# A change to a kernel

A Trainium2 kernel in raw Bass. Each change is traced through the code before it is run; then its result is given, and at the end why.

## The inputs

From the reference program:

~~~python
D_MODEL = 1024
BATCH = 1
SEQ = 128
DEPTH = 2
DEC_BATCH = 1
DEC_SEQ = 512
PAST_LEN = 256
GRID_W = 64
D_MIX = D_MODEL
N_DIFF_HEADS = 4
DIFF_HEAD_DIM = 64
DIFF_V_DIM = 2 * DIFF_HEAD_DIM
D_DIFF_QK = N_DIFF_HEADS * 2 * DIFF_HEAD_DIM
D_DIFF = N_DIFF_HEADS * DIFF_V_DIM
N_MLA_HEADS = 4
MLA_NOPE_DIM = 64
MLA_ROPE_DIM = 32
MLA_V_DIM = 128
Q_LORA = 256
KV_LORA = 128
D_MLA = N_MLA_HEADS * MLA_V_DIM
D_IN_PROJ = 2 * D_DIFF_QK + D_DIFF + Q_LORA + KV_LORA + MLA_ROPE_DIM
D_FF = 2816
N_EXPERTS = 8
TOP_K = 2
D_FF_EXPERT = 1408
N_DENSE = (DEPTH + 1) // 2
N_MOE = DEPTH // 2
ROPE_THETA = 10000.0
RMS_EPS = 1e-6
Q_BLOCK = 128
kernel_name = "hymba_diffmla_diffusion_step"
~~~

The reference program's inputs, by name, type and shape:

~~~text
x_prompt: float32 [1, 128, 1024]
x_sample: float32 [1, 512, 1024]
cache_diff_k: float32 [1, 2, 256, 4, 128]
cache_diff_v: float32 [1, 2, 256, 4, 128]
cache_mla_ckv: float32 [1, 2, 256, 128]
cache_mla_krope: float32 [1, 2, 256, 32]
c: float32 [1, 1024]
c_ctx: float32 [1024]
w_ada: float32 [2, 1024, 6144]
b_ada: float32 [2, 6144]
norm_mix_g: float32 [2, 1024]
norm_ffn_g: float32 [2, 1024]
w_in: float32 [2, 1024, 1952]
mla_q_norm_g: float32 [2, 256]
mla_kv_norm_g: float32 [2, 128]
w_uq: float32 [2, 256, 384]
w_uk: float32 [2, 128, 256]
w_uv: float32 [2, 128, 512]
diff_lq1: float32 [2, 64]
diff_lk1: float32 [2, 64]
diff_lq2: float32 [2, 64]
diff_lk2: float32 [2, 64]
diff_subln_g: float32 [2, 128]
w_o: float32 [2, 1024, 1024]
w_gate: float32 [1, 1024, 2816]
w_up: float32 [1, 1024, 2816]
w_down: float32 [1, 2816, 1024]
router: float32 [1, 1024, 8]
moe_w_gate: float32 [1, 8, 1024, 1408]
moe_w_up: float32 [1, 8, 1024, 1408]
moe_w_down: float32 [1, 8, 1408, 1024]
final_norm_g: float32 [1024]
~~~

## The kernel

This version passes the check below. Parts that the changes do not touch are left out, as marked.

~~~python
import math
from contextlib import ExitStack
import numpy as np
import concourse.bass as bass
from concourse import mybir
P = 128
D_MODEL, KC = 1024, 8
N_LAT, N_PROMPT = 512, 128
T = N_LAT + N_PROMPT
TX = T + 2
TT = T // P
PAST = 256
# ... lines 13 to 16 left out
HEADS, HD = 4, 64
QL, KVL, ROPE, NOPE = 256, 128, 32, 64
MQK = NOPE + ROPE
D_FF, FC = 2816, 22
NE, D_FFE, FCE = 8, 1408, 11
SLOTS = 17
GRID_W, THETA, EPS = 64, 10000.0, 1e-6
# ... lines 24 to 31 left out
SUBS_KEPT, SUB_F = 2, 1024
TH = T // 2
# ... lines 34 to 114 left out
def plan():
    main, aux = {}, {}
    main_freed, aux_freed = [], []
    def m(label, sem, val):
        main[label] = len(main_freed)
        main_freed.append((sem, val))
    def left_out():
        main[("left out", len(main_freed))] = len(main_freed)
        main_freed.append(main_freed[-3])
# ... lines 124 to 130 left out
    for l in range(DEPTH):
# ... lines 132 to 152 left out
        while len(main_freed) % 3:
            left_out()
# ... lines 155 to 164 left out
        while len(main_freed) % 3 != 1:
            left_out()
        for d in range(KC):
            m(("o", l, d), "x_upd", (24 if l else 0) + d + 1)
        if l == 0:
            x(("norm", l, "ffn"), "var_ready", 4 * l + 4)
# ... lines 171 to 176 left out
        else:
            x(("logits",), "logits_out", 1)
            m(("token_sq",), "var_ready", 4 * l + 4)
            m(("token_logits",), "lg_ready", 1)
# ... lines 181 to 192 stand in the diff
    return main, aux, main_freed, aux_freed
MAIN, AUX, MAIN_FREED, AUX_FREED = plan()
NO_PRODUCT = {n for label, n in MAIN.items() if label[0] in ("left out", "prompt_scores", "ada0", "kr")}
NOT_COUNTED = {n for label, n in AUX.items() if label[0] in ("ada0", "logits") or label[-1] in ("ckv", "cq")}
def products(label):
    n = MAIN[label]
    return 1 + next(k for k in range(n) if n - 1 - k not in NO_PRODUCT)
# ... lines 200 to 205 left out
    def add(label, piece, ks, cs, group, sem="main_done"):
        labels.append(label)
        value = {"main_done": MAIN, "aux_done": AUX}[sem][group] + 1 if sem != "down_first" else group
# ... lines 209 to 217 left out
        for half in range(2):
# ... lines 219 to 266 left out
def build(nc, d):
# ... lines 268 to 285 left out
    with ctx:
        def sb(name, shape, dt=f32):
            return ctx.enter_context(nc.sbuf_tensor(name, shape, dt))
# ... lines 289 to 293 left out
        vecs = sb("vecs", [P, NV])
        mod = sb("mod", [P, DEPTH, 48, 2])
        gain = sb("gain", [P, DEPTH, 2, KC, 2])
        cond = sb("cond", [P, KC, 2])
        lam_in = sb("lam_in", [HD, DEPTH, 2, 2])
        lam_prod = sb("lam_prod", [HD, DEPTH, 2])
        lam_e = sb("lam_e", [P, DEPTH, 2])
        neg_lam = sb("neg_lam", [P, DEPTH])
        subg = sb("subg", [P, DEPTH])
        early_place = (nc.sbuf_base + 31) // 32 * 32
        cos_d, sin_d = sb("cos_d", [P, N_LAT]), sb("sin_d", [P, N_LAT])
        cos_m, sin_m = sb("cos_m", [P, N_LAT]), sb("sin_m", [P, N_LAT])
        ident, ones, before = sb("ident", [P, P]), sb("ones", [P, P]), sb("before", [P, P])
        small = sb("small", [P, 64 + 5 + SLOTS + 32])
# ... lines 308 to 310 left out
        group_sum = small[:, 69 + SLOTS:101 + SLOTS]
        sq_place = (nc.sbuf_base + 31) // 32 * 32
        sq = sb("sq", [P, 2, T])
        rb = sb("rb", [P, T])
        stat = sb("stat", [P, ITEMS, 7])
        cond32 = sb("cond32", [P, KC, 32])
        silu = sb("silu", [P, 2, KC])
        prompt_tok = sb("prompt_tok", [P, HEADS, P])
        ada_rows_t = sq[:, :, 0:512]
        router_w = sb("router_w", [P, KC, NE])
        lg = sb("lg", [P, TT, NE])
        rt = sb("rt", [P, 8, TT, NE])
        rv = sb("rv", [P, 12, TT])
# ... lines 324 to 330 stand in the diff
        token_i = nc.alloc_sbuf_tensor_at("token_i", [P, TT, P], i32, offset=sq_place + 4 * T)
        SMALL_W = 2 * 384 + 256 + 512 + KC * ROPE + T
        ATT = 4 * NKEY + 4 * T + 4 * NKEY + NKEY + 2 * T + NKEY + 4 * LAT_KEYS + 2 * LAT_KEYS
        AR = ATT + 2 * 512 + RING * RING_F + SMALL_W + KC * TX + 2 * SUBS_KEPT * SUB_F
        HT = KC * TX
        zone_at = (nc.sbuf_base + 31) // 32 * 32
        zone = sb("zone", [P, HT + AR])
# ... lines 338 to 418 left out
        xg = zone[:, xg_at:xg_at + HT].rearrange("p (k n) -> p k n", k=KC)
        shift_row = [zone[:, small_at + c * D_MODEL:small_at + (c + 1) * D_MODEL] for c in range(2)]
        logits_t = zone[:, HT + sub_at + SUBS_KEPT * SUB_F:HT + sub_at + SUBS_KEPT * SUB_F + TX]
# ... lines 422 to 424 left out
        onehot = rb[:].rearrange("p (t n) -> p t n", t=TT)
        token_rstd, router32 = rv[:, 11], cond32[:, :, 0:NE]
# ... lines 427 to 445 left out
        ps = ctx.enter_context(nc.psum_tensor("ps", [P, 8 * 512], f32))
# ... lines 447 to 464 left out
        main_done, aux_done = sem("main_done"), sem("aux_done")
        cond_ready, lam_exp, lam_prod_ready, mod_ready = sem("cond_ready"), sem("lam_exp"), sem("lam_prod_ready"), sem("mod_ready")
        mod_late, mod_rows, mods_in = sem("mod_late"), sem("mod_rows"), [sem(f"mods_in{i}") for i in range(2)]
        ada_rows, late_rows, groups_done = sem("ada_rows"), sem("late_rows"), sem("groups_done")
# ... lines 469 to 471 left out
        var_ready, std_ready, xn_ready, h_ready = sem("var_ready"), sem("std_ready"), sem("xn_ready"), sem("h_ready")
# ... lines 473 to 488 left out
        htok_scaled, htok_ready, first_shifted = sem("htok_scaled"), sem("htok_ready"), sem("first_shifted")
# ... lines 490 to 492 left out
        logits_out, onehot_ready = sem("logits_out"), sem("onehot_ready")
        first_zero = sem("first_zero")
        rows_done = sem("rows_done")
# ... lines 496 to 508 left out
        X_FIRST = 3
# ... lines 510 to 579 left out
        def _(sp):
# ... lines 581 to 586 left out
            sp.dma_start(ident[:], d["ident"]).then_inc(small_in, 16)
# ... lines 588 to 682 left out
        def _(pool):
            steps_done = [0]
            def link(ins):
                steps_done[0] += 1
                ins.then_inc(pool_step, 1)
                pool.wait_ge(pool_step, steps_done[0])
            nc.gpsimd.memset(cond32[:], 0.0).then_inc(cond_zero, 1)
            nc.gpsimd.memset(ones[:], 1.0).then_inc(ones_ready, 1)
            nc.gpsimd.memset(eps_t[:], EPS).then_inc(ones_ready, 1)
# ... lines 692 to 737 left out
            for t in range(SHIFT_EARLY):
                pool.wait_ge(htok_scaled, t + 1)
# ... lines 740 to 758 left out
            pool.drain().then_inc(y_left, 1)
            pool.wait_ge(weights_ready, 1)
            rows, in_last, local, keep, step = rv[:, 1:3], rw[:, 0:2], rw[:, 2:4], rw[:, 4:6], rw[:, 6:9]
# ... lines 762 to 770 left out
            pool.drain().then_inc(row_at_ready, 1)
# ... lines 772 to 775 left out
            pool.drain().then_inc(hot_ready, 1)
# ... lines 777 to 800 left out
        def _(act):
            act.wait_ge(cond_gates, 16)
            act.wait_ge(cond_zero, 1)
            nc.scalar.activation(cond32[:, :, 0:2], cond[:], ACT.Silu).then_inc(cond_ready, 1)
# ... lines 805 to 813 left out
            def root(v, row=rb):
                act.wait_ge(var_ready, v)
                nc.scalar.activation(row[:, 0:T], row[:, 0:T], ACT.Sqrt).then_inc(std_ready, 1)
            def sub_hi_part(q):
# ... lines 818 to 821 left out
                nc.scalar.activation(sub_of(HI, q), raw_w, ACT.Copy).then_inc(t_hi, 1)
            def modulate(n, l, which, split=True, ks=range(KC)):
                for k in ks:
                    act.wait_ge(xn_ready, 8 * n + k + 1)
                    s0 = 0 if which == 0 else 24
                    for c, (a, b) in enumerate(((0, N_LAT), (N_LAT, T))):
                        ins = nc.scalar.activation(h_t[:, k, a:b], h_t[:, k, a:b], ACT.Identity,
                                                   bias=mod[:, l, s0 + k, c:c + 1],
                                                   scale=gain[:, l, which, k, c:c + 1])
                    ins.then_inc(h_ready, 1)
                    if split:
                        act.wait_ge(h_ready, 8 * n + k + 1)
                        nc.scalar.activation(h_hi[:, k, 0:T], h_t[:, k, :], ACT.Copy).then_inc(h_hi_ready, 1)
            def raw_item(l, r):
# ... lines 836 to 840 left out
                nc.scalar.activation(halves(raw[:, n % 2, :]), main_halves(("rope", l, r)),
                                     ACT.Copy, scale=1.0 if r < 4 else -D_SCALE).then_inc(raw_ready, 1)
            def query_raw(l):
# ... lines 844 to 846 left out
                nc.scalar.activation(raw_m, main_pair(("rope", l, 8)), ACT.Copy, scale=-M_SCALE).then_inc(raw_ready, 1)
# ... lines 848 to 854 left out
            for l in range(DEPTH):
                q = SUB_AT[("lora", l, 0)]
                if l == 0:
# ... lines 858 to 860 left out
                    act.wait_ge(var_ready, 1)
                    nc.scalar.activation(token_rstd, token_rstd, ACT.Sqrt).then_inc(std_ready, 1)
# ... lines 863 to 891 left out
                for g in range(0 if l else 3):
# ... lines 893 to 896 left out
                    nc.scalar.activation(halves(lora_raw[:, g, :]), src, ACT.Copy).then_inc(lora_ready, 1)
# ... lines 898 to 903 left out
                act.wait_ge(groups_done, 4 * (l + 1))
                nc.scalar.activation(halves(kr_raw), main_halves(("kr", l)), ACT.Copy).then_inc(kr_copied, 1)
# ... lines 906 to 933 left out
                def attention(f, between, ahead=lambda i: None):
# ... lines 935 to 954 left out
                    def values_out(i):
# ... lines 956 to 959 left out
                        if f == 0:
                            nh = len(heads)
                            nc.scalar.activation(d_tok[:, qt, heads[0]:heads[0] + nh, :],
                                                 ps[:, o:o + nh * P].rearrange("p (h n) -> p h n", h=nh), ACT.Copy).then_inc(pv_evac, 1)
# ... lines 964 to 969 left out
                        for n, h in enumerate(heads):
                            ins = nc.scalar.activation(m_out(qt)[:, h, :], ps[:, o + P * n:o + P * n + P], ACT.Copy,
                                                       scale=stat[:, HEADS * qt + h, 4:5])
# ... lines 973 to 980 left out
                    def turned(i):
                        nt, o = 6 if item(f, i)[2] else len(item(f, i)[1]), turned_at(f, i)
                        nc.scalar.activation(pt_buf[:, i % 2, 0:nt, :], ps[:, o:o + nt * P].rearrange("p (k n) -> p k n", k=nt),
                                             ACT.Copy).then_inc(pt_ready, 1)
                    exps(0)
                    for i in range(N_ITEMS):
# ... lines 987 to 990 left out
                        if f and i == 0:
                            nc.scalar.activation(stat[:, :, 5], stat[:, :, 5], ACT.Sqrt).then_inc(hstd_ready, 1)
# ... lines 993 to 1012 left out
                for n in (1, 2):
                    m, (v0, v1) = MAIN[("uv", l, n)], UV_TILES[n]
                    act.wait_ge(main_done, m + 1)
                    nc.scalar.activation(v_n[:, v0:v1, :], ps[:, 1024 * (m % 3):1024 * (m % 3) + 512 * (v1 - v0)].rearrange(
                        "p (t n) -> p t n", n=512), ACT.Copy).then_inc(vm_ready, 1)
# ... lines 1018 to 1024 left out
                def turned_hi(f, tt, n):
                    act.wait_ge(o_turned, N_TURN * l + n + 1)
                    nc.scalar.activation(h_hi[:, 4 * f:4 * f + 4, tt * P:(tt + 1) * P],
                                         ps[:, O_AT:O_AT + 512].rearrange("p (h n) -> p h n", h=4), ACT.Copy,
                                         scale=subg[:, l:l + 1] if f == 0 else 1.0).then_inc(o_hi, 1)
# ... lines 1030 to 1037 left out
                for k in range(KC):
# ... lines 1039 to 1045 left out
                    if l == 0 and k == 0:
                        nc.scalar.activation(f_hi[:, :, T:TX], mod[:, 0, 24:32, :], ACT.Copy).then_inc(shift_hi, 1)
# ... lines 1048 to 1068 left out
                if l == 0:
                    for half, js in enumerate(FF_HALF):
                        for j in js:
# ... lines 1072 to 1084 left out
                            nc.scalar.activation(hid_hi[:, j - js[0], :], sil[:, j % 2, :], ACT.Copy).then_inc(hid_hi_ready, 1)
# ... lines 1086 to 1088 left out
                        for d_ in range(KC):
# ... lines 1090 to 1092 left out
                            if half:
                                act.wait_ge(x_upd, 16 + d_ + 1)
                                square(1, "mix", d_, x_t[:, d_, :])
                                if d_ == 0:
                                    act.wait_ge(gain_ready, 4 + KC - GAINS_EARLY)
                                for c, (a, b) in enumerate(((0, N_LAT), (N_LAT, T))):
                                    ins = nc.scalar.activation(f_hi[:, d_, a:b], x_t[:, d_, a:b], ACT.Copy, scale=gain[:, 1, 0, d_, c:c + 1])
# ... lines 1100 to 1105 stand in the diff
            act.wait_ge(var_ready, 8)
            nc.scalar.activation(token_rstd, token_rstd, ACT.Sqrt).then_inc(std_ready, 1)
            nc.scalar.activation(eps_t[:, 1:2], eps_t[:, 0:1], ACT.Exp)
            act.wait_ge(token_ready, 1)
            for t in range(TT):
# ... lines 1111 to 1122 stand in the diff
                    o = 1024 * (MAIN[("xtok", t)] % 3)
                else:
# ... lines 1125 to 1131 stand in the diff
                nc.scalar.activation(dst, ps[:, 512 * bank:512 * bank + kn * P].rearrange("p (k n) -> p k n", k=kn),
                                     ACT.Copy).then_inc(ehi_ready, 1)
            def piece_hi(s, n):
                act.wait_ge(*expert_arrival(s, n))
                act.wait_ge(pc_done, NPC * s + n + 1)
                a = slice(0, piece_size(n % NPC))
                nc.scalar.activation(w_hi[:, n % SPLITS, a], mraw[:, n % MRING, a], ACT.Copy).then_inc(w_hi_ready, 1)
# ... lines 1139 to 1176 left out
                turned("xb")
                ahead(20)
            def weigh_first(t):
                act.wait_ge(gathered[t], 32)
# ... lines 1181 to 1190 stand in the diff
            expert_hi(SLOTS - 1, True)
            act.wait_ge(hot_turned, 1)
            nc.scalar.activation(hot_t, ps[:, 1024:1024 + T], ACT.Copy).then_inc(hot_out, 1)
            def last_rows(half):
                act.wait_ge(pc_done, pieces_done(SLOTS - 1, NPC - 2 + half))
                act.wait_ge(y_left, SLOTS)
                nc.scalar.activation(ybuf[:, 512 * half:512 * half + 512], ps[:, 3072 + 512 * half:3584 + 512 * half],
                                     ACT.Copy).then_inc(y_half, 1)
# ... lines 1199 to 1205 left out
            nc.scalar.activation(eps_t[:, 1:2], eps_t[:, 0:1], ACT.Sqrt)
            for t in range(TT):
                act.wait_ge(x_upd, 32 + t + 1)
                nc.scalar.activation(as_blocks(picked[:, t, 0, :]), x_tok(t), ACT.Square, accum_out=sums[:, 0, t:t + 1]).then_inc(sq_ready, 1)
                act.wait_ge(sq_ready, sq_at(DEPTH, "fin", 0) + t + 1)
                nc.scalar.activation(sums[:, 1, t:t + 1], sums[:, 0, t:t + 1], ACT.Sqrt, bias=eps_t[:, 0:1],
                                     scale=1.0 / D_MODEL).then_inc(std_ready, 1)
        @block.vector
        def _(dve):
            steps_done = [0]
            def link(ins):
                steps_done[0] += 1
                ins.then_inc(dve_step, 1)
                dve.wait_ge(dve_step, steps_done[0])
# ... lines 1220 to 1243 left out
            def add_square(l, kind, k):
# ... lines 1245 to 1251 left out
                ins = nc.vector.tensor_tensor(rb[:], other, sq[:, n % 2, :], ALU.add).then_inc(sq_used, 2 if k == 1 else 1)
# ... lines 1253 to 1255 left out
            def norm(n, l, v, aux_label, split=None, beside=lambda k: None):
                dve.wait_ge(aux_done, AUX[aux_label] + 1)
                nc.vector.tensor_scalar(rb[:], AUXP, 1.0 / D_MODEL, EPS, ALU.mult, ALU.add).then_inc(var_ready, 1)
                dve.wait_ge(std_ready, v)
                link(nc.vector.reciprocal(rb[:], rb[:]))
                for k in range(KC + 2):
                    if k < KC:
                        nc.vector.tensor_tensor(h_t[:, k, :], x_t[:, k, :], rb[:], ALU.mult).then_inc(xn_ready, 1)
# ... lines 1264 to 1266 left out
            def first_norm():
# ... lines 1268 to 1271 left out
                def shift_and_gain(v):
# ... lines 1273 to 1282 left out
                    nc.vector.drain().then_inc(gain_ready, 1)
                def scaled(k):
                    nc.vector.tensor_tensor(h_t[:, k, :], x_t[:, k, :], rb[:], ALU.mult).then_inc(xn_ready, 1)
# ... lines 1286 to 1288 left out
                nc.vector.tensor_scalar(token_rstd, ps[:, o:o + TT], 1.0 / D_MODEL, EPS, ALU.mult, ALU.add).then_inc(var_ready, 1)
                dve.wait_ge(std_ready, 1)
                nc.vector.reciprocal(token_rstd, token_rstd).then_inc(norm_rstd, 1)
# ... lines 1292 to 1329 left out
            def key_rope(l):
                rows = slice(NOPE, MQK)
# ... lines 1332 to 1336 left out
                nc.vector.stream_shuffle(kr_raw[rows, 0:N_LAT], kr_ps[:, 0:N_LAT], SWAP_M).then_inc(kr_summed, 1)
# ... lines 1338 to 1348 left out
            def query_sum(l):
                dve.wait_ge(rot_used, 9 * l + 9)
                for h in range(HEADS):
                    rows = slice(ROPE * h, ROPE * h + ROPE)
# ... lines 1353 to 1371 left out
            for l in range(DEPTH):
# ... lines 1373 to 1401 left out
                nc.vector.tensor_scalar(rb[:], AUXP, 1.0 / KVL, EPS, ALU.mult, ALU.add).then_inc(var_ready, 1)
                dve.wait_ge(std_ready, 4 * l + 2)
                link(nc.vector.reciprocal(rb[:], rb[:]))
                nc.vector.scalar_tensor_tensor(ckv_t[:, PAST:NKEY], lora_raw[:, 0, :], vecs[:, V_KVN + l:V_KVN + l + 1],
                                               rb[:], ALU.mult, ALU.mult).then_inc(lat_normed, 1)
                dve.wait_ge(lat_normed, 2 * l + 1)
                dve.wait_ge(sq_used, sq_at(l, "lora", 2) + 1)
                nc.vector.tensor_scalar(rb[:], AUXP, 1.0 / QL, EPS, ALU.mult, ALU.add).then_inc(var_ready, 1)
# ... lines 1410 to 1560 left out
                def ffn_gain(k0, k1):
                    dve.wait_ge(mod_rows, mods_before([(l, 32 + k) for k in range(k0, k1)]))
                    make_gain(l, 1, k0, k1)
                    nc.vector.drain().then_inc(gain_ready, 1)
# ... lines 1565 to 1605 left out
                if l == 0:
                    dve.wait_ge(aux_done, AUX[("norm", 0, "ffn")] + 1)
                    nc.vector.tensor_scalar(token_scale, AUXP, 1.0 / D_MODEL, EPS, ALU.mult, ALU.add).then_inc(var_ready, 1)
# ... lines 1609 to 1613 left out
                if l == 0:
                    for half, js in enumerate(FF_HALF):
# ... lines 1616 to 1642 left out
                        if half:
                            dve.wait_ge(mod_rows, mods_before([(1, c) for c in range(16)]))
                            make_gain(1, 0)
                            nc.vector.drain().then_inc(gain_ready, 1)
# ... lines 1647 to 1659 left out
                                dve.wait_ge(shift_hi, 2)
                                nc.vector.tensor_tensor(f_lo[:, :, T:TX], mod[:, 1, 0:8, :], f_hi[:, :, T:TX].bitcast(f32),
                                                        ALU.subtract).then_inc(shift_split, 1)
                    add_square(1, "mix", KC - 1)
# ... lines 1664 to 1677 stand in the diff
            link(nc.vector.drain())
            by_e = lg[:].unsqueeze(3).to_broadcast([P, TT, NE, NE])
            by_o = lg[:].unsqueeze(2).to_broadcast([P, TT, NE, NE])
            def flat(a):
                return a.rearrange("p t e o -> p t (e o)")
            def add_shift(t):
                dve.wait_ge(htok_scaled, t + 1)
# ... lines 1685 to 1687 left out
            link(nc.vector.tensor_tensor(cmp_b[:], by_o, by_e, ALU.is_equal))
            link(nc.vector.tensor_tensor(flat(cmp_b[:]), flat(cmp_b[:]), small[:, 0:64].unsqueeze(1).to_broadcast([P, TT, NE * NE]), ALU.mult))
# ... lines 1690 to 1692 left out
            link(nc.vector.tensor_scalar(rt[:, 2], rt[:, 1], 0.0, None, ALU.is_equal))
            link(nc.vector.tensor_scalar(rt[:, 3], rt[:, 1], 1.0, None, ALU.is_equal))
            link(nc.vector.reduce_max(rv[:, 0], lg[:], AXX))
            nc.vector.tensor_tensor(rt[:, 0], lg[:], rv[:, 0].unsqueeze(2).to_broadcast([P, TT, NE]), ALU.subtract).then_inc(lmax_ready, 1)
# ... lines 1697 to 1703 left out
            to_all, to_pairs = [P, TT, NE], [P, NE, TT]
            in_expert = AUXP[:, TT * NE:(TT + 1) * NE]
            rank = AUXP[:, 0:TT * NE].rearrange("p (t e) -> p t e", e=NE)
            c58 = cmp_a[:, 0].rearrange("p a b -> p (a b)")[:, 0:NE * TT].rearrange("p (a b) -> p a b", a=NE)
# ... lines 1708 to 1713 left out
            b = step(nc.vector.reciprocal(rv[:, 4], rv[:, 3]))
# ... lines 1715 to 1717 left out
            b = step(nc.vector.tensor_tensor(probs, probs, rv[:, 4].unsqueeze(2).to_broadcast(to_all), ALU.mult))
            after(a)
            a = step(nc.vector.tensor_tensor(cmp_a[:, 0], cnt[:, 1].unsqueeze(1).to_broadcast([P, NE, NE]), tri8, ALU.mult))
# ... lines 1721 to 1726 left out
            for c in range(2):
                b = step(nc.vector.reduce_sum(rv[:, 5 + c], part[c], AXX))
# ... lines 1729 to 1731 left out
            b = step(nc.vector.tensor_tensor(rv[:, 7], rv[:, 5], rv[:, 6], ALU.add))
            after(a)
            a = step(nc.vector.tensor_tensor(rt[:, 5], rank, cnt[:, 3].unsqueeze(1).to_broadcast(to_all), ALU.add))
            after(b)
            b = step(nc.vector.reciprocal(rv[:, 8], rv[:, 7]))
            after(a)
            by_place = [step(nc.vector.tensor_tensor(part[c], rt[:, 2 + c], rt[:, 5], ALU.mult)) for c in range(2)]
            after(b)
            for c in range(2):
                step(nc.vector.tensor_tensor(rv[:, 9 + c], rv[:, 5 + c], rv[:, 8], ALU.mult))
            for c in range(2):
# ... lines 1743 to 1750 stand in the diff
                                             cnt[:, 3, 1:8].unsqueeze(1).to_broadcast([P, SLOTS, 7]), ALU.is_ge))
                link(nc.vector.reduce_sum(slot_e[:], c17, AXX))
                nc.vector.tensor_copy(slot_i[:], slot_e[:]).then_inc(slots_ready, 1)
            iota = ps[:, 3584:3584 + P]
# ... lines 1755 to 1763 stand in the diff
            def piece_lo(s, n):
                dve.wait_ge(*expert_arrival(s, n))
                dve.wait_ge(w_hi_ready, NPC * s + n + 1)
                a = slice(0, piece_size(n % NPC))
# ... lines 1768 to 1773 left out
            def expert_lo(s, last):
# ... lines 1775 to 1778 left out
                def turned(c):
                    j = TR_OF[c]
                    if c in ("xa", "xb"):
                        half = ("xa", "xb").index(c)
                        a = slice(4 * half, 4 * half + 4)
                        dst, hi, kn = xs_lo[:, a, :], xs_hi[:, a, :], 4
                    else:
                        a = slice(*BLK[c])
# ... lines 1787 to 1816 left out
            nc.vector.drain().then_inc(eact_ready, G_EACT)
            nc.vector.drain().then_inc(y_evac, 1)
            nc.vector.tensor_copy(iota_row, iota)
            piece_lo(0, 0)
            nc.vector.drain().then_inc(weights_ready, 1)
# ... lines 1822 to 1835 left out
            def update(t):
                dve.wait_ge(main_done, MAIN[("moe", t)] + 1)
# ... lines 1838 to 1860 left out
        def _(pe):
# ... lines 1862 to 1885 left out
            def sum_chunks(n, label):
                claim_aux(label)
                pe.wait_ge(acc_ready, n)
                both(AUXP, ones[:], rb[:], True, True).then_inc(aux_done, 1)
# ... lines 1890 to 1893 left out
            pe.drain().then_inc(pc_done, SPLITS)
# ... lines 1895 to 1900 left out
            def ada(l, c, out):
                w = arrived(("ada", l, c)).rearrange("p (k n) -> p k n", k=4)
                half = c % 2
                for g in range(4):
                    nc.tensor.matmul(out[32 * g:32 * g + 32, :], cond32[:, 4 * half + g, :], w[:, g, :],
                                     start=half == 0, stop=half == 1, tile_position=(0, 32 * g)).then_inc(w_used, 1)
            def sum_groups(rows, out):
                pairs = rows.rearrange("p u (c q i) -> p q u c i", q=4, i=32)
                for g in range(4):
                    nc.tensor.matmul(out[32 * g:32 * g + 32, :].rearrange("p (u c i) -> p u c i", u=2, i=2), group_sum,
                                     pairs[:, g, :, :, 0:2], start=True, stop=True, tile_position=(0, 32 * g)).then_inc(sums_turned, 1)
# ... lines 1912 to 1941 left out
            ins.then_inc(main_done, products(("norm0",)))
# ... lines 1943 to 1947 left out
            for l in range(DEPTH):
# ... lines 1949 to 1952 left out
                def project_group(labels, ready, x_hi=h_hi, x_lo=h_lo, extra=0, beside=lambda k: None, inside=lambda k, label: None):
# ... lines 1954 to 1956 left out
                    for k in range(KC):
                        pe.wait_ge(ready[0], ready[1] + k + 1)
                        for label in labels:
# ... lines 1960 to 1963 left out
                            if k == KC - 1:
                                ins.then_inc(main_done, products(label))
                            inside(k, label)
                        beside(k)
                def split_both(label, w, x_hi, x_lo, k0, k1, kn, extra=0):
                    w_hi_, w_lo_ = w
                    o = 1024 * (MAIN[label] % 3)
                    for k in range(k0, k1):
                        for n, (a, b) in enumerate(((w_lo_, x_hi), (w_hi_, x_lo), (w_hi_, x_hi))):
                            for half in range(2):
                                wide = TH + half * extra
# ... lines 1975 to 1990 left out
                def project(label):
                    claim_main(label)
                    split_both(label, split_sub(label), h_hi, h_lo, 0, KC, KC).then_inc(main_done, products(label))
                def key_part():
# ... lines 1995 to 1997 left out
                    for k0 in (0, 4):
                        for n, part in enumerate((h_lo, h_hi)):
                            for half in range(2):
                                for g in range(4):
# ... lines 2002 to 2004 left out
                                    if k0 == 4 and n == 1 and half == 1:
                                        ins.then_inc(groups_done, 1)
                def key_sums():
                    rows = slice(NOPE, MQK)
                    claim_main(("kr_sum", l))
                    pe.wait_ge(kr_copied, l + 1)
                    both(main_pair(("kr_sum", l))[rows], group_sum, kr_raw, True, True, (0, NOPE)).then_inc(main_done, 1)
# ... lines 2012 to 2054 left out
                for v in range(8):
                    value_tile(v).then_inc(main_done, products(("vd", l, v)))
                def attention(f, last_values, values_ready, beside, first=lambda i: None):
                    base = items_before(l, f)
                    def scores(i):
# ... lines 2060 to 2081 left out
                        rows = [(0, HD), (HD, P)] if f == 0 else [(0, MQK)]
# ... lines 2083 to 2158 left out
                def latent_query(label, c):
# ... lines 2160 to 2162 left out
                    ins.then_inc(main_done, products(label))
# ... lines 2164 to 2170 left out
                def latent_values(n):
# ... lines 2172 to 2175 left out
                    ins.then_inc(main_done, products(("uv", l, n)))
# ... lines 2177 to 2245 left out
                first_out(4, KC).then_inc(main_done, products(("o", l, 0)))
# ... lines 2247 to 2249 left out
                if l == 0:
                    pe.wait_ge(shift_split, 1)
                    for half, js in enumerate(FF_HALF):
                        for j in js:
                            if j == 0:
                                project_group([("gate", 0), ("up", 0)], (h_split, 8), f_hi, f_lo, 2,
                                             lambda k: sum_chunks(2, ("norm", 0, "ffn")) if k == 2 else None)
                                pe.wait_ge(var_ready, 4)
                                continue
# ... lines 2259 to 2266 left out
                                ins = split_down(("down", half, d_), w, part * kn // 2, (part + 1) * kn // 2,
                                                 kn, js[0] if d_ == 0 else None)
                                ins.then_inc(main_done if part else down_first, 1)
            claim_aux(("logits",))
# ... lines 2271 to 2297 stand in the diff
                o = 1024 * (MAIN[("htok", t)] % 3)
# ... lines 2299 to 2305 stand in the diff
            sel = rt[:, 4].rearrange("p t e -> p (t e)")
            nc.tensor.matmul(AUXP[:, 0:TT * NE], before[:], sel, start=True, stop=False)
            for t in range(TT - 1):
                behind = AUXP[:, NE * (t + 1):NE * TT].rearrange("p (t e) -> p t e", e=NE)
                nc.tensor.matmul(behind, ones[:], rt[:, 4, t].unsqueeze(1).to_broadcast([P, TT - 1 - t, NE]), start=False, stop=t == TT - 2)
            for t in range(TT):
# ... lines 2312 to 2319 stand in the diff
                    ins = nc.tensor.transpose(ps[:, 512 * bank + k * P:512 * bank + (k + 1) * P],
                                              xs[:, (4 * half + k) * P:(4 * half + k + 1) * P], ident[:])
                return ins
            def x_turn(t):
                if t < TT - 1:
                    claim_main(("xtok", t))
                    o, done, by = 1024 * (MAIN[("xtok", t)] % 3), main_done, products(("xtok", t))
                else:
                    claim_aux(("xtok", t))
                    pe.wait_ge(w_split, 1)
                    o, done, by = 3072, aux_done, 1
                for k in range(KC):
                    ins = nc.tensor.transpose(ps[:, o + k * P:o + (k + 1) * P], x_t[:, k, t * P:(t + 1) * P], ident[:])
                ins.then_inc(done, by)
            for t in range(X_FIRST):
                x_turn(t)
            pe.wait_ge(first_zero, 1)
            for t in range(TT):
                wait_shifted(pe, t)
                pe.wait_ge(onehot_ready, t + 1)
                for half in range(2):
                    bank = turn_bank(("xa", "xb")[half])
                    for k in range(4):
                        ins = nc.tensor.matmul(ps[:, 512 * bank + k * P:512 * bank + (k + 1) * P],
                                               htok[:, t, (4 * half + k) * P:(4 * half + k + 1) * P], onehot[:, t, :],
# ... lines 2345 to 2352 stand in the diff
                return nc.tensor.matmul(out, a_hi, b_hi, start=False, stop=stop)
            def expert_products(s, last):
                def tr(c):
                    bank = turn_bank(c)
# ... lines 2357 to 2363 left out
                    for n, k in enumerate(range(*BLK[c])):
                        ins = nc.tensor.transpose(ps[:, 512 * bank + n * P:512 * bank + (n + 1) * P],
                                                  eact[:, k * P:(k + 1) * P], ident[:])
# ... lines 2367 to 2394 left out
                if last:
                    pe.wait_ge(hot_ready, 1)
                    for t in range(TT):
                        ins = nc.tensor.transpose(ps[:, 1024 + t * P:1024 + (t + 1) * P], hot[:, t, :], ident[:])
# ... lines 2399 to 2410 left out
            for t in range(TT):
                pe.wait_ge(both_weighed, t + 1)
                claim_main(("moe", t))
                o = 1024 * (MAIN[("moe", t)] % 3)
                for half in range(2):
                    nc.tensor.matmul(ps[:, o + 512 * half:o + 512 * half + 512], ident[:], picked[:, t, 0, 512 * half:512 * half + 512],
                                     start=True, stop=False)
                for half in range(2):
# ... lines 2419 to 2425 stand in the diff
    def axial(width):
        half = width // 4
        freqs = np.float32(THETA) ** (-np.arange(half, dtype=np.float32) / np.float32(half))
        cos, sin = [], []
        for block, pos in enumerate((rows, cols)):
# ... lines 2431 to 2440 left out
    out["ident"] = np.eye(P, dtype=np.float32)
    out["before"] = np.triu(np.ones((P, P), np.float32), 1)
    small = np.concatenate([np.tril(np.ones((NE, NE)), -1).ravel(), np.r_[-1, np.arange(1, TT) * P], np.arange(SLOTS) * P])
# ... lines 2444 to 2450 left out
_OUTS = {"y": (T, D_MODEL), "new_k": (DEPTH, P, HEADS, N_PROMPT), "new_v": (DEPTH, N_PROMPT, HEADS * P),
# ... lines 2452 to 2499 left out
~~~

## The check

Each version is built for the chip and then run in the instruction-level simulator with its race detector on. The run must end, and the outputs must be finite and agree with the reference within bounds. A version can fail by a data race, a semaphore race, a deadlock, NaN or inf, wrong values, a read of memory that it has not written, or a refusal by the build. The simulator fills memory that was never written with NaN and refuses most reads of bytes that still belong to an earlier tile. The race detector takes semaphore waits and drains, with what follows from them, as order. Queue order serves between TensorE's matmuls and transposes, except in the row-tile case below; on another engine it does not order a compute instruction's write after an earlier compute instruction's read, whatever the distance. It also counts as data races, when nothing orders them, two engines on one PSUM bank and 32-partition quadrant, reads included; two matmuls from different row tiles of one tiling mode into one bank and quadrant; and two Pool instructions in which different Q7 cores both read or both write the same 16 partitions, the cores being counted from each operand's start partition. A wait on an engine's compute instruction covers its earlier compute instructions. Most reads of SBUF or PSUM bytes last written under another tensor's name are refused, padding included.

## Change 1, to the kernel above

~~~diff
--- before.py
+++ after.py
@@ -181,12 +181,12 @@
             for t in range(TT):
                 m(("htok", t), "htok_scaled", t + 1)
             x(("rank",), "onehot_ready", TT)
-            while len(main_freed) % 3:
-                left_out()
             for t in range(TT - 1):
                 if len(main_freed) % 3 == 2:
                     left_out()
                 m(("xtok", t), "x_turned", t + 1)
+            while len(main_freed) % 3 != 2:
+                left_out()
             x(("xtok", TT - 1), "x_turned", TT)
             for t in range(TT):
                 m(("moe", t), "x_upd", 32 + t + 1)
@@ -324,7 +324,7 @@
         cnt = sb("cnt", [P, 4, NE])
         rowi, row_at = sb("rowi", [P, 2, TT], u32), sb("row_at", [P, 2, TT], u32)
         rw = sb("rw", [P, 9, TT])
-        eps_t, sums = sb("eps_t", [P, 2]), sb("sums", [P, 2, TT])
+        eps_t, sums = sb("eps_t", [P, 3]), sb("sums", [P, 2, TT])
         slot_e = sb("slot_e", [P, SLOTS])
         slot_i = sb("slot_i", [P, SLOTS], i32)
         token_of = sb("token_of", [P, 16], i32)
@@ -1100,6 +1100,7 @@
                                 ins.then_inc(h_hi_ready, 1)
                                 if d_ == 0:
                                     nc.scalar.activation(f_hi[:, :, T:TX], mod[:, 1, 0:8, :], ACT.Copy).then_inc(shift_hi, 1)
+            nc.scalar.activation(eps_t[:, 2:3], eps_t[:, 0:1], ACT.Sqrt)
             act.wait_ge(groups_done, 4 * DEPTH + 4)
             nc.scalar.activation(logits_t[:, 0:TH], ps[:, 3072:3072 + TH], ACT.Copy)
             nc.scalar.activation(logits_t[:, TH:TX], ps[:, 3584:3584 + TX - TH], ACT.Copy).then_inc(logits_out, 1)
@@ -1111,12 +1112,9 @@
                 act.wait_ge(main_done, MAIN[("htok", t)] + 1)
                 o = 1024 * (MAIN[("htok", t)] % 3)
                 nc.scalar.activation(htok[:, t, :], ps[:, o:o + 1024], ACT.Copy, scale=token_rstd[:, t:t + 1]).then_inc(htok_scaled, 1)
-                if t == 1:
+                if t == 2:
                     act.wait_ge(lmax_ready, 1)
                     nc.scalar.activation(rt[:, 0], rt[:, 0], ACT.Exp).then_inc(lexp_ready, 1)
-            act.wait_ge(htok_scaled, TT - 1)
-            nc.scalar.activation(ps[:, 2048:3072].rearrange("p (k n) -> p k n", k=KC), ident[:].unsqueeze(1).to_broadcast([P, KC, P]),
-                                 ACT.Copy, scale=0.0).then_inc(first_zero, 1)
             def x_copied(t):
                 if t < TT - 1:
                     act.wait_ge(main_done, MAIN[("xtok", t)] + 1)
@@ -1125,7 +1123,11 @@
                     act.wait_ge(aux_done, AUX[("xtok", t)] + 1)
                     o = 3072
                 nc.scalar.activation(x_tok(t), as_blocks(ps[:, o:o + 1024]), ACT.Copy).then_inc(x_turned, 1)
-            for t in range(X_FIRST):
+            x_copied(0)
+            act.wait_ge(htok_scaled, TT - 1)
+            nc.scalar.activation(ps[:, 2048:3072].rearrange("p (k n) -> p k n", k=KC), ident[:].unsqueeze(1).to_broadcast([P, KC, P]),
+                                 ACT.Copy, scale=0.0).then_inc(first_zero, 1)
+            for t in range(1, X_FIRST):
                 x_copied(t)
             def tr_hi(dst, bank, n, kn):
                 act.wait_ge(etr_done, n)
@@ -1181,10 +1183,11 @@
                 nc.scalar.activation(picked[:, t, 0, :], picked[:, t, 0, :], ACT.Copy, scale=rw[:, 4, t:t + 1]).then_inc(first_weighed, 1)
             for n in range(SPLITS):
                 piece_hi(0, n)
+                if n == 0:
+                    x_copied(X_FIRST)
             for half in range(2):
                 tr_hi(xs_hi[:, 4 * half:4 * half + 4, :], turn_bank(("xa", "xb")[half]), half + 1, 4)
-            for t in range(X_FIRST, TT):
-                x_copied(t)
+            x_copied(TT - 1)
             act.wait_ge(rows_out, 16 * TT)
             with act.Fori(0, SLOTS - 1) as s:
                 expert_hi(s, False)
@@ -1664,14 +1667,14 @@
                     scaled_rest(KC - 1, 1, 0)
             dve.wait_ge(main_done, MAIN[("token_sq",)] + 1)
             o = 1024 * (MAIN[("token_sq",)] % 3)
-            nc.vector.tensor_scalar(token_rstd, ps[:, o:o + TT], 1.0 / D_MODEL, EPS, ALU.mult, ALU.add).then_inc(var_ready, 1)
+            nc.vector.tensor_scalar(token_rstd, ps[:, o:o + T].rearrange("p (t n) -> p t n", n=P)[:, :, 0], 1.0 / D_MODEL, EPS, ALU.mult, ALU.add).then_inc(var_ready, 1)
             dve.wait_ge(std_ready, 8)
             link(nc.vector.reciprocal(token_rstd, token_rstd))
             dve.sem_inc(token_ready, 1)
             dve.wait_ge(main_done, MAIN[("token_logits",)] + 1)
             o = 1024 * (MAIN[("token_logits",)] % 3)
-            by_t = ps[:, o:o + TT * NE].rearrange("p (t e) -> p t e", e=NE)
-            by_c = ps[:, o + TT * NE:o + (TT + 2) * NE].rearrange("p (c e) -> p c e", e=NE)
+            by_t = ps[:, o:o + T].rearrange("p (t n) -> p t n", n=P)[:, :, 0:NE]
+            by_c = ps[:, o + T:o + T + 2 * P].rearrange("p (c n) -> p c n", n=P)[:, :, 0:NE]
             link(nc.vector.tensor_tensor(lg[:], by_t, token_rstd.unsqueeze(2).to_broadcast([P, TT, NE]), ALU.mult))
             nc.vector.tensor_tensor(lg[:, 0:TT - 1], lg[:, 0:TT - 1], by_c[:, 0:1, :].to_broadcast([P, TT - 1, NE]), ALU.add)
             nc.vector.tensor_tensor(lg[:, TT - 1], lg[:, TT - 1], by_c[:, 1], ALU.add).then_inc(lg_ready, 1)
@@ -1743,8 +1746,8 @@
                 after(by_place[c])
                 a = step(nc.vector.reduce_sum(rv[:, 1 + c], part[c], AXX))
             after(a)
+            nc.vector.tensor_tensor(rv[:, 0], rv[:, 1], rv[:, 2], ALU.min).then_inc(rows_done, 1)
             nc.vector.tensor_copy(rowi[:], rv[:, 1:3]).then_inc(rows_ready, 1)
-            nc.vector.drain().then_inc(rows_done, 1)
             def slots_known():
                 c17 = cmp_b[:, 0:2].rearrange("p t a b -> p (t a b)")[:, 0:SLOTS * 7].rearrange("p (a b) -> p a b", a=SLOTS)
                 link(nc.vector.tensor_tensor(c17, slot_rows.unsqueeze(2).to_broadcast([P, SLOTS, 7]),
@@ -1755,9 +1758,7 @@
             dve.wait_ge(rows_done, 1)
             dve.wait_ge(iota_ready, 1)
             for t in range(TT):
-                link(nc.vector.tensor_scalar(onehot[:, t], iota, rv[:, 1, t:t + 1], None, ALU.is_equal))
-                nc.vector.scalar_tensor_tensor(onehot[:, t], iota, rv[:, 2, t:t + 1], onehot[:, t],
-                                               ALU.is_equal, ALU.add).then_inc(onehot_ready, 1)
+                nc.vector.tensor_scalar(onehot[:, t], iota, rv[:, 0, t:t + 1], None, ALU.is_equal).then_inc(onehot_ready, 1)
                 if t >= SHIFT_EARLY:
                     add_shift(t)
             slots_known()
@@ -2271,27 +2272,37 @@
             pe.wait_ge(router_ready, 1)
             for k in range(KC):
                 pe.wait_ge(xg_ready, k + 1)
+                if k == KC - 1:
+                    for half in range(2):
+                        wide = TH + 2 * half
+                        for g in range(4):
+                            rows = slice(32 * g, 32 * g + 32)
+                            ins = nc.tensor.matmul(ps[rows, 3072 + 512 * half:3072 + 512 * half + wide], cond32[rows, k, :],
+                                                   xg[rows, k, TH * half:TH * half + wide], start=False, stop=True, tile_position=(32 * g, 32 * g))
+                            if half == 1:
+                                ins.then_inc(groups_done, 1)
+                    continue
                 g = k % 4
                 for half in range(2):
                     wide = TH + 2 * half
-                    ins = nc.tensor.matmul(ps[32 * g:32 * g + 32, 3072 + 512 * half:3072 + 512 * half + wide], cond32[:, k, :],
-                                           xg[:, k, TH * half:TH * half + wide], start=k < 4, stop=k >= 4, tile_position=(0, 32 * g))
-                    if k >= 4 and half == 1:
-                        ins.then_inc(groups_done, 1)
+                    nc.tensor.matmul(ps[32 * g:32 * g + 32, 3072 + 512 * half:3072 + 512 * half + wide], cond32[:, k, :],
+                                     xg[:, k, TH * half:TH * half + wide], start=k < 4, stop=False, tile_position=(0, 32 * g))
             claim_main(("token_sq",))
             pe.wait_ge(acc_ready, 4)
             o = 1024 * (MAIN[("token_sq",)] % 3)
             for t in range(TT):
-                ins = nc.tensor.matmul(ps[:, o + t:o + t + 1], rb[:, t * P:(t + 1) * P], ones[:, 0:1], start=True, stop=True)
+                ins = nc.tensor.matmul(ps[:, o + t * P:o + (t + 1) * P], rb[:, t * P:(t + 1) * P], ones[:], start=True, stop=True)
             ins.then_inc(main_done, 1)
+            repeated = group_sum[:, 0:NE].unsqueeze(1).to_broadcast([P, P // NE, NE])
+            def in_turn(o, n):
+                return ps[:, o + n * P:o + (n + 1) * P].rearrange("p (r e) -> p r e", e=NE)
             claim_main(("token_logits",))
             pe.wait_ge(logits_out, 1)
             o = 1024 * (MAIN[("token_logits",)] % 3)
             for t in range(TT):
-                nc.tensor.matmul(ps[:, o + t * NE:o + (t + 1) * NE], logits_t[:, t * P:(t + 1) * P], group_sum[:, 0:NE], start=True, stop=True)
+                nc.tensor.matmul(in_turn(o, t), logits_t[:, t * P:(t + 1) * P], repeated, start=True, stop=True)
             for c in range(2):
-                ins = nc.tensor.matmul(ps[:, o + (TT + c) * NE:o + (TT + c + 1) * NE], logits_t[:, T + c:T + c + 1].to_broadcast([P, P]),
-                                       group_sum[:, 0:NE], start=True, stop=True)
+                ins = nc.tensor.matmul(in_turn(o, TT + c), logits_t[:, T + c:T + c + 1].to_broadcast([P, P]), repeated, start=True, stop=True)
             ins.then_inc(main_done, 1)
             def htok_rows(t):
                 claim_main(("htok", t))
@@ -2299,7 +2310,7 @@
                 for k in range(KC):
                     ins = nc.tensor.transpose(ps[:, o + k * P:o + (k + 1) * P], xg[:, k, t * P:(t + 1) * P], ident[:])
                 ins.then_inc(main_done, 1)
-            for t in range(3):
+            for t in range(4):
                 htok_rows(t)
             claim_aux(("rank",))
             pe.wait_ge(sel_ready, 1)
@@ -2312,8 +2323,7 @@
                 ins = nc.tensor.matmul(AUXP[:, TT * NE:(TT + 1) * NE], ones[:], rt[:, 4, t], start=t == 0, stop=t == TT - 1)
             ins.then_inc(aux_done, aux_products(("rank",)))
             nc.tensor.matmul(ps[:, 3584:3584 + P], ones[:], before[:], start=True, stop=True).then_inc(iota_ready, 1)
-            for t in range(3, TT):
-                htok_rows(t)
+            htok_rows(TT - 1)
             def x_transposes(half):
                 bank = turn_bank(("xa", "xb")[half])
                 for k in range(4):
@@ -2345,8 +2355,9 @@
                                                start=t == 0 and k == 0, stop=t == TT - 1 and k == 3)
                     if t == TT - 1:
                         ins.then_inc(etr_done, (1, 1 + G_ETR)[half])
-            for t in range(X_FIRST, TT):
-                x_turn(t)
+                if t == 0:
+                    x_turn(X_FIRST)
+            x_turn(TT - 1)
             def split_product(out, a_hi, a_lo, b_hi, b_lo, start, stop):
                 nc.tensor.matmul(out, a_lo, b_hi, start=start, stop=False)
                 nc.tensor.matmul(out, a_hi, b_lo, start=False, stop=False)
@@ -2419,7 +2430,7 @@
                     pe.wait_ge(y_half, half + 1)
                     ins = nc.tensor.matmul(ps[:, o + 512 * half:o + 512 * half + 512], hot_t[:, t * P:(t + 1) * P],
                                            ybuf[:, 512 * half:512 * half + 512], start=False, stop=True)
-                ins.then_inc(main_done, 1)
+                ins.then_inc(main_done, products(("moe", t)))
 def constants():
     t = np.arange(N_LAT)
     rows, cols = (t // GRID_W).astype(np.float32), (t % GRID_W).astype(np.float32)
~~~

### Trace

1. The diff, hunk by hunk.
 - plan: the padding before the `xtok` entries goes; a pad to `% 3 == 2` comes after them.
 - `eps_t` becomes [P, 3]; ACT writes column 2 with a Sqrt.
 - ACT: the `lmax_ready` wait moves from t == 1 to t == 2. `x_copied(0)` moves ahead of the zeroing of `ps[:, 2048:3072]`. `x_copied(3)` moves after `piece_hi(0, 0)`; `x_copied(4)` stays after `tr_hi`.
 - DVE: strided reads of `token_sq` and `token_logits`; `rv[:, 0] = min(rv[:, 1], rv[:, 2])` carries `rows_done` and the drain goes; one `is_equal` per t builds `onehot`.
 - PE: router chunk k = 7 is split over four 32-row tiles. `token_sq` and `token_logits` write 128 columns each. Four `htok` come before rank. `x_turn(3)` follows one-hot t = 0. `moe` increments by `products`.

2. Slot arithmetic. The l = 1 `o` entries start at residue 1 and there are 8, so `token_sq` has an index B of residue 0. Then logits is B+1 and htok0..4 are B+2..B+6 (slots 2, 0, 1, 2, 0). The length now has residue 1: xtok0 B+7 (slot 1), left out B+8, xtok1 B+9 (slot 0), xtok2 B+10 (slot 1), left out B+11, xtok3 B+12 (slot 0), left out B+13 (slot 1), moe0 B+14 (slot 2). Before, xtok0..3 were B+9, B+10, B+12, B+13, and moe0 was B+14 too.

3. Counts on `main_done`. `products` gives xtok0 1, xtok1 2 (B+8 skipped), xtok2 1, xtok3 2, moe0 2 (B+13 skipped), moe1..4 1. Each wait is `MAIN[...] + 1`, so the sums match. A plain 1 at moe0 would have been short; `products(("moe", t))` supplies the 2.

4. Claims, each taking `main_freed[n-3]` by the rule that `left_out` copies. htok3 needs htok_scaled 1, htok4 2, xtok0 3, xtok1 5, xtok2 x_turned 1, xtok3 x_turned 2. moe0 gets htok_scaled 4 through the left-out chain, moe1 x_turned 4, moe2 x_turned 3 (copied from B+10). Each names the last reader of that slot in this plan.

5. Is there a cycle? `x_turn(2)` needs `x_copied(0)`, which ACT runs before `first_zero` and which needs only xtok0. Then ACT zeroes, PE passes `first_zero`, and ACT copies 1 and 2. PE runs one-hot t = 0, then `x_turn(3)` on x_turned 2, which `x_copied(1)` gives. ACT does `piece_hi(0, 0)` before it waits for xtok3, so `w_split` for `x_turn(4)` can still arrive. `tr_hi` needs one-hot t = 4, ahead of `x_turn(4)` on PE. No cycle appears in these lines.

6. The `lmax_ready` move. ACT scales htok0..2, then waits for DVE's subtraction, which needs logits already issued by PE. PE's htok3 needs htok_scaled 1 only. htok4 stays behind rank, and ACT reaches t = 4 only after the Exp. Closed.

7. Zeroing banks 4 and 5. htok3 was in slot 2, and `act.wait_ge(htok_scaled, TT - 1)` (4) still stands before the write. PE's concurrent work is in slots 0 and 1, so no bank is shared. `x_turn(3)` in the middle of the one-hot accumulation writes banks 0 and 1. Do its transposes disturb the accumulation bits? The Trainium skill's PSUM page confines a first matmul's clearing to its own bank and quadrants, and the zeroing points to banks 4 and 5 for xa/xb; `turn_bank` itself is left out.

8. Router k = 7. For g = 0..3, partitions 32g..32g+31 of `cond32` and `xg` go to output partitions 32g.. at tile (32g, 32g). The sum over K is spread over four output groups, which `group_sum` adds later, so the total is the same. k = 0..3 start groups 0..3, k = 4..6 add to groups 0..2, and k = 7 adds to all with start=False; each bit was set by k < 4. Width is 320 or 322, within a bank. Do different row tiles share a bank and quadrant? Tile g writes only quadrant g. Against the earlier (0, 32g) matmuls the tiling mode differs and the row tile spans all 128 rows, so the rule on row tiles of one mode does not apply.

9. `groups_done` gets one increment per g on half 1, 4 in all as before (k = 4..7). ACT waits 12, so every row tile has signalled, and its half 0 was issued earlier on the same tile. The TensorE page of the Trainium skill lists 32-aligned combined row and column positions up to 96, so the operands are legal.

10. `token_sq`: `ones[:]` is [P, 128]; outputs are 0..639 in slot 0, t = 0..3 in bank 0 and t = 4 in bank 1. DVE reads column 0 of each block: [P, 5]. `token_logits`: seven blocks of 128 from 1024 reach 1919, under 2048; blocks 0..3 are in bank 2 and 4..6 in bank 3. `repeated` is [P, 16, 8]. `by_t` takes columns 0:8 of five blocks, `by_c` of the last two. start=True clears bits and not data, and nothing accumulates here.

11. One-hot by minimum. SLOTS = 17 = 10 + 7 fits experts padded to whole slots of 128 rows. A token's two experts differ, so at most one of its rows is below 128, and the minimum matches `iota` exactly when the old sum did. The old reader of `rv[:, 0]` is the subtraction before `lmax_ready`; `after(a)` waits a much later DVE step, covering it. The pointer read comes after `rows_done`, now on the min itself.

12. The removed drain. It also covered the `rowi` copy. `rows_ready` stays on that copy, and the DVE wait reads only `rv[:, 0]` and iota. Any other waiters on `rows_done` would be in left-out lines; `row_at` work on Pool sits behind `weights_ready`, a later DVE drain. The removed `link` ordered the in-place second pass, which is gone.

13. `eps_t[:, 2:3]` is inside Pool's full memset of `eps_t`. ACT writes it late, after both layers, and no printed line reads it. The wait ordering ACT after the memset is left out. 12 bytes instead of 8 is negligible growth.

14. `x_copied(3)` now runs before the one-hot loop ends. If `x_tok(3)` lay over `htok`, which PE still reads, that would be a race. Its placement is left out; `x_tok(0..2)` were already written before this loop in the passing code. For `x_copied(0)`, the main_done wait covers all earlier PE reads.

15. Weighing. No fault follows from printed lines. The remaining risks are unseen placement of `x_tok(3)` and any unseen waiters on `rows_done`. The riskiest new access is the row-tiled accumulation in banks 6 and 7, closed by `tile_position=(32 * g, 32 * g)` with output rows 32g and four `groups_done` increments. The forecast is a pass.

Verdict before the run: it passes the check (chance of passing: 78 in 100).

### Result

The version passed the check. It also gave the right result on a Trainium2 chip.

## Why change 1 passed

A near version deadlocked:

~~~text
DeadlockException: Deadlock detected!
simulate(): machine quiescent with 8 timeline(s) still parked — deadlock:
  The program has branches, so an instruction said to be still to come may never run.
  Core 0: DVE is stuck at I-5398 (EventSemaphore, just before kernel.py:1844): main_done (Sem126) is 162 and must be >= 163. Everything found on this core that adds to it has run; PE I-13957 (Matmult, kernel.py:2431) is the last in program order.
  Core 0: PE is stuck at I-13966 (EventSemaphore, just after kernel.py:2431): barrier_Pool_Activation_PE_DVE_SP_release (Sem97) is 0 and must be >= 1. PL I-13973 (EventSemaphore) would add 4, but comes 1 instruction after I-13972, where PL is stuck.
[cut]
~~~

From that version to this one:

~~~diff
--- before.py
+++ after.py
@@ -2431,5 +2431,5 @@
                     ins = nc.tensor.matmul(ps[:, o + 512 * half:o + 512 * half + 512], hot_t[:, t * P:(t + 1) * P],
                                            ybuf[:, 512 * half:512 * half + 512], start=False, stop=True)
-                ins.then_inc(main_done, 1)
+                ins.then_inc(main_done, products(("moe", t)))
 def constants():
     t = np.arange(N_LAT)
~~~

The easiest place to break is the `main_done` count. The new padding, `while len(main_freed) % 3 != 2`, puts a left-out entry directly before `moe` 0. With B for `token_sq`, `xtok` 3 is B+12, the left-out entry B+13, and `moe` 0 to 4 are B+14 to B+18. Before the change `xtok` 3 was B+13, so an increment of 1 was enough.

Waits use `MAIN[...] + 1`, so an entry that issues no product must still be counted. `ins.then_inc(main_done, products(("moe", t)))` does so: 2 for t = 0 and 1 for the others. This rule comes from the kernel's own `plan` and `products`.

The near version kept `ins.then_inc(main_done, 1)` and stayed one short from `moe` 0 on. Its message shows DVE parked with `main_done` at 162, needing 163, after PE's last matmul. That is likely `update(4)`: MAIN of `moe` 4 is then 162 and B is 144, which has residue 0 as the plan requires. The earlier updates could still pass, each on the next tile's increment; only the last had none to follow.

The slots hold too. `xtok` 3 claims `x_turned` 2, `moe` 0 takes `htok_scaled` 4 through the left-out chain, and `moe` 1 takes `x_turned` 4.

The trace in hindsight. The forecast was right. Step 3 decided it: `moe` 0 must add 2, and "A plain 1 at moe0 would have been short" is what the near run shows. The indices in step 2 and the claims in step 4 recount correctly.

Step 14 is false in "`x_tok(0..2)` were already written before this loop": the old ACT code issued those copies after `first_zero`, the semaphore that also admits PE to the loop, so nothing printed placed `x_tok(1..2)` before it.

Steps 11, 12, 13 and 14 lean partly on left-out lines: slot assignment, any other `rows_done` waiters, the memset order and the placement of `x_tok(3)`. The pass closes these for the simulator, and the row-tiled accumulation of step 8 too; the separate chip run gave the right result.

To carry over. When a change moves padding entries in a plan whose waits are absolute indices, recount the increment of the first real entry after each pad, and test the last wait against the total.
